# A change to a kernel

A Trainium2 kernel in raw Bass. Each change is traced through the code before it is run; then its result is given, and at the end why.

## The inputs

From the reference program:

~~~python
D_MODEL = 2048
BATCH = 1
SEQ = 256
DEPTH = 2
MIX = D_MODEL
HALF = MIX // 2
HEAD_DIM = 128
N_HEADS = HALF // HEAD_DIM
POOL_WINDOWS = (2, 4, 8, 16)
POOL_GROUPS = len(POOL_WINDOWS)
POOL_GW = HALF // POOL_GROUPS
MOBA_BLOCK = 256
MOBA_TOPK = 3
MOBA_Q_CHUNK = 64
DSA_TOPK_MAX = 256
DSA_IDX_HEADS = 8
DSA_IDX_DIM = 64
DSA_Q_CHUNK = 128
CONV_WIDTH = 31
N_EVEN = (DEPTH + 1) // 2
N_ODD = DEPTH // 2
EVEN_WIDTHS = (HALF, HALF, HALF, HALF, MIX)
EVEN_IN = 4 * HALF + MIX
ODD_WIDTHS = (HALF, HALF, HALF, DSA_IDX_HEADS * DSA_IDX_DIM, DSA_IDX_HEADS, DSA_IDX_DIM, HALF, HALF, MIX)
ODD_IN = 5 * HALF + DSA_IDX_HEADS * DSA_IDX_DIM + DSA_IDX_HEADS + DSA_IDX_DIM + MIX
EPS = 1e-6
NEG_INF = -1e30
kernel_name = 'hybrid_pool_moba_dsa_conformer_trunk'
_drawn_inputs = setup_inputs
def setup_inputs(seed: int = 0) -> dict:
    key = jax.random.key(seed)
    ks = jax.random.split(key, 18)
    f32 = jnp.float32
    def nrm(k, shape, s):
        return jax.random.normal(k, shape, f32) * s
    return {
        'x': nrm(ks[0], (BATCH, SEQ, D_MODEL), 1.0),
        'c': nrm(ks[1], (BATCH, D_MODEL), 1.0),
        'norm_g': 1.0 + nrm(ks[2], (DEPTH, D_MODEL), 0.02),
        'ada_w': nrm(ks[3], (DEPTH, D_MODEL, 3 * D_MODEL), 0.5 * D_MODEL ** -0.5),
        'ada_b': nrm(ks[4], (DEPTH, 3 * D_MODEL), 0.02),
        'w_out': nrm(ks[5], (DEPTH, MIX, D_MODEL), MIX ** -0.5),
        'ev_w_in': nrm(ks[6], (N_EVEN, D_MODEL, EVEN_IN), D_MODEL ** -0.5),
        'pool_w': nrm(ks[7], (N_EVEN, POOL_GROUPS, POOL_GW, POOL_GW), POOL_GW ** -0.5),
        'pool_scale': 1.0 + nrm(ks[8], (N_EVEN, HALF), 0.1),
        'moba_qn': 1.0 + nrm(ks[9], (N_EVEN, HEAD_DIM), 0.02),
        'moba_kn': 1.0 + nrm(ks[10], (N_EVEN, HEAD_DIM), 0.02),
        'od_w_in': nrm(ks[11], (N_ODD, D_MODEL, ODD_IN), D_MODEL ** -0.5),
        'dsa_qn': 1.0 + nrm(ks[12], (N_ODD, HEAD_DIM), 0.02),
        'dsa_kn': 1.0 + nrm(ks[13], (N_ODD, HEAD_DIM), 0.02),
        'conv_w': nrm(ks[14], (N_ODD, CONV_WIDTH, HALF), CONV_WIDTH ** -0.5),
        'conv_b': nrm(ks[15], (N_ODD, HALF), 0.02),
        'conv_ln_g': 1.0 + nrm(ks[16], (N_ODD, HALF), 0.02),
        'conv_ln_b': nrm(ks[17], (N_ODD, HALF), 0.02),
    }
def setup_inputs(seed=0):
    import zlib
    import numpy as np
    out = dict(_drawn_inputs(seed))
    spreads = {}
    factors = {'norm_g': 5.089,
     'ada_b': 2.986,
     'pool_scale': 3.602,
     'moba_qn': 8.0,
     'moba_kn': 8.0,
     'dsa_qn': 8.0,
     'dsa_kn': 8.0,
     'conv_b': 8.0,
     'conv_ln_g': 8.0,
     'conv_ln_b': 8.0}
    for name, (base, spread) in spreads.items():
        noise = np.random.default_rng([zlib.crc32(name.encode()), seed]).standard_normal(out[name].shape)
        drawn = base * np.exp(spread * noise) if base else spread * noise
        out[name] = __import__('jax').numpy.asarray(drawn.astype(out[name].dtype))
    for name, factor in factors.items():
        out[name] = (out[name] * factor).astype(out[name].dtype)
    return out
~~~

## The kernel

This version passes the check below. Parts that the changes do not touch are left out, as marked.

~~~python
from contextlib import ExitStack
import concourse.bass as bass
from concourse import mybir
F32 = mybir.dt.float32
F32R = mybir.dt.float32r
ALU = mybir.AluOpType
ACT = mybir.ActivationFunctionType
AX_X = mybir.AxisListType.X
P = 128
D_MODEL = 2048
SEQ = 256
HALF = D_MODEL // 2
KC = D_MODEL // P
HC = HALF // P
QT = SEQ // P
# ... lines 16 to 19 left out
IDX_HEADS = 8
IDX_DIM = 64
CONV_WIDTH = 31
PAD = CONV_WIDTH - 1
KEYS = P + SEQ
U0, Q0, V0, G0, O0 = 0, 8, 24, 32, 48
AB1, QI1, KW1, Q1, V1, G1, O1 = 64, 80, 84, 85, 101, 109, 125
N_SLABS = 141
AHEAD = 2
K0, K1 = Q0 + 8, Q1 + 8
PIECE = 1024
UNITS = D_MODEL // P
GROUP = 4
# ... lines 33 to 43 stand in the diff
def wide_done(i):
    return 2 * (i + 1) + 4
C_C = 0
C_NORM = C_C + KC
C_ADAB = C_NORM + 2 * KC
C_PSC = C_ADAB + len(PIECES) * HC
C_QK = C_PSC + HC
C_CW = C_QK + 4
C_CB = C_CW + HC * CONV_WIDTH
# ... lines 53 to 58 stand in the diff
    first = 4 * UNITS
    for w0, w1, rate in UNIT_RATES:
# ... lines 61 to 67 left out
    for w0, w1, taps in ((72, 86, 7), (86, 94, 8), (94, 98, 3), (98, 101, 8), (101, 102, 4), (102, 104, 7),
                         (104, 106, 4), (106, 110, 6)):
# ... lines 70 to 75 left out
def build(nc, xT, params, pool_w, w_slabs, ada_units, x1_dram, outT):
    ctx = ExitStack()
    with ctx:
        def sb(name, shape, dt=F32):
            return ctx.enter_context(nc.sbuf_tensor(name, shape, dt))
        def sem(name):
            return ctx.enter_context(nc.semaphore(name))
        raw = sb("raw", [P, 4, 8, P])
# ... lines 84 to 90 stand in the diff
            pre = early.enter_context(nc.sbuf_tensor("pre", [P, RING - 4, PIECE], F32))
        both_g = sb("both_g", [P, KC, 2, SEQ], F32R)
        ghi, glo = both_g[:, :, 0, :], both_g[:, :, 1, :]
        X = sb("X", [P, KC, SEQ])
        V = sb("V", [P, QT, HALF])
        Y = sb("Y", [P, HC, SEQ])
        U = sb("U", [P, HC, PAD + SEQ])
        T = sb("T", [P, 2, SEQ])
        SG = sb("SG", [P, 2, SEQ])
        SP = sb("SP", [P, 2, KEYS])
# ... lines 101 to 105 left out
        ident = sb("ident", [P, P])
        ones = sb("ones", [P, P])
        QI = sb("QI", [P, IDX_HEADS // 2, SEQ])
        KW = sb("KW", [P, SEQ])
        KI = sb("KI", [P, SEQ])
        par = sb("par", [P, N_PAR])
        cact = sb("cact", [P, KC])
# ... lines 113 to 118 stand in the diff
        nm = sb("nm", [P, 2, QT])
        ls = sb("ls", [P, 2, QT])
# ... lines 121 to 128 left out
        psum = [ctx.enter_context(nc.psum_tensor(f"bank{i}", [P, 512], F32)) for i in range(8)]
        Z, S, PT, O, M, XB = psum[0:2], psum[2:4], psum[4], psum[5], psum[6], psum[7]
# ... lines 131 to 137 left out
        x_in = [sem(f"x_in{i}") for i in range(2)]
        raw_in = [sem(f"raw_in{i}") for i in range(4)]
        wide_in = [sem(f"wide_in{i}") for i in range(4)]
        ada_in = [sem(f"ada_in{i}") for i in range(RING)]
        hi_done = sem("hi_done")
        lo_done = sem("lo_done")
# ... lines 144 to 152 stand in the diff
        pool_self = sem("pool_self")
        dve_seq = sem("dve_seq")
# ... lines 155 to 163 left out
        q_read = sem("q_read")
# ... lines 165 to 169 left out
        qk_stat = sem("qk_stat")
# ... lines 171 to 174 left out
        gain_ready = sem("gain_ready")
# ... lines 176 to 182 left out
        pv_done, o_copied = sem("pv_done"), sem("o_copied")
# ... lines 184 to 192 left out
        def run(eng, w0, w1, step):
            with eng.Fori(0, (w1 - w0) // 2) as t:
                step(w0, t)
                step(w0 + 1, t)
            if (w1 - w0) % 2:
                step(w1 - 1, None)
        def now(w, t):
            return w if t is None else w + 2 * t
        def unit_slot(n):
            return n % RING if n < FIRST else n % 4
        def unit_uses(n, t):
            uses = n // RING + 1 if n < FIRST else -(-FIRST // RING) + (n - FIRST) // 4 + 1
            return uses if t is None else uses + t
        def unit_at(n):
            slot = unit_slot(n)
            return ada[:, slot, :] if slot < 4 else pre[:, slot - 4, :]
# ... lines 209 to 213 left out
        def x_written(eng, layer, count):
            last = (O0, O1)[layer] + count - 1
# ... lines 216 to 222 stand in the diff
            return w // 2 if t is None else w // 2 + t
        def wide_tiles(i):
# ... lines 225 to 227 left out
        def load_wide(eng, i):
            if i >= 4:
# ... lines 230 to 237 stand in the diff
                if w >= UNSPLIT + 2:
                    eng.wait_ge(lo_done, 2 * now(w, t) + half + 1)
                elif not half:
                    eng.wait_ge(pe_half, wide_done(w - 4))
# ... lines 242 to 252 left out
        def _(sp):
            sp.sem_inc(lo_done, 4 + 2 * UNSPLIT)
            sp.sem_inc(ada_done, 4)
            sp.dma_start(par[:], params).then_inc(par_in, 16)
            def load_units(n, count, t):
                for u in range(count):
                    unit = n + u if t is None else n + u + 4 * t
                    if n >= FIRST:
                        sp.wait_ge(ada_done, unit + 1)
                    elif unit >= RING:
# ... lines 263 to 301 stand in the diff
                    run(sp, w0, w1, step)
            for j in range(KC - 4, KC):
                w = O1 + j
                sp.wait_ge(z_free[w % 2], w // 2 + 2)
                sp.dma_start(outT[:, j:j + 1, :], X[:, j:j + 1, :]).then_inc(last_store, 16)
            sp.wait_ge(last_store, 4 * 16)
        @block.gpsimd
        def _(pool):
            n = [0]
            def own(ins):
# ... lines 312 to 319 stand in the diff
            pool.affine_select(out=ident[:], in_=ident[:], compare_op=ALU.not_equal, fill=1.0, base=0,
                               pattern=[[-1, P]], channel_multiplier=1).then_inc(const, 1)
            pool.memset(U[:, :, 0:PAD], 0.0).then_inc(const, 1)
            pool.iota(rc[:], pattern=[[1, 16]], base=1, channel_multiplier=0,
                      allow_small_or_imprecise_dtypes=True).then_inc(const, 1)
            for c0, c1, q0 in ((0, P, 0), (P, KEYS, P)):
                own(pool.iota(D[:, c0:c1], pattern=[[1, c1 - c0]], base=-q0, channel_multiplier=-1,
# ... lines 327 to 335 stand in the diff
                own(pool.partition_all_reduce(squared, squared, P, bass.bass_isa.ReduceOp.add))
                for q in range(QT):
                    pool.dma_start(qsum[:, q, w - Q1:w - Q1 + 1], squared[0:1, q * P:(q + 1) * P])\
                        .then_inc(q_sum[w % 2], 16)
            def slopes(layer, heads=range(HC)):
                mask = D if layer == 0 else MK
                for h in heads:
                    a = HC * layer + h
                    if a >= 2:
                        pool.wait_ge(s_added, a - 1)
                    pool.tensor_scalar(DS[:, a % 2, :], mask[:], 2.0 ** -(h + 1), None, ALU.mult)\
                        .then_inc(ds_ready, 1)
# ... lines 348 to 359 left out
            def add_square(j):
# ... lines 361 to 365 left out
                pool.sem_inc(stat_done, 1)
            def store_x(layer, m):
# ... lines 368 to 385 stand in the diff
            for c0, c1, q0 in ((0, P, 0), (P, KEYS, P)):
# ... lines 387 to 404 stand in the diff
                q_stats(w)
            pool.wait_ge(mask_ready, 1)
# ... lines 407 to 418 left out
        def _(act):
# ... lines 420 to 426 left out
            def hi(w, t, halves=(0, 1)):
                for half in halves:
                    slot = half_slot(w, half)
                    act.wait_ge(raw_in[slot], 16 * half_uses(w, half, t))
                    if w >= UNSPLIT + 2:
                        act.wait_ge(pe_half, 2 * now(w, t) + half + 1)
                    act.activation(whi[:, slot], raw[:, slot], ACT.Copy).then_inc(hi_done, 1)
# ... lines 434 to 438 left out
            def square_x(i, j):
                if i >= 2:
                    act.wait_ge(stat_done, i - 1)
                act.activation(T[:, i % 2, :], X[:, j, :], ACT.Square).then_inc(sq_done, 1)
            def full_h(chunks):
                for j in chunks:
                    col = shift_col(0, j)
                    act.wait_ge(xr_done, j + 1)
                    act.activation(X[:, j, :], X[:, j, :], ACT.Identity, bias=mod[:, col:col + 1])\
                       .then_inc(h_done, 1)
                    act.wait_ge(h_done, j + 1)
                    act.activation(hhi[:, j, :], X[:, j, :], ACT.Copy).then_inc(hhi_done, 1)
# ... lines 451 to 456 left out
            def step_qk(w, t, q0, kind, layer):
                hi(w + AHEAD, t)
                evict_qk(w, t, q0, kind, layer)
            def evict_qk(w, t, q0, kind, layer):
                product(w, t)
                gain = qgain[:, layer:layer + 1] if kind == "q" else 1.0
                act.activation(X[:, bass.ds(now(w, t) - q0, 1), :].rearrange("p a t -> p (a t)"),
                               Z[w % 2][:, 0:SEQ], ACT.Copy, scale=gain)
                if layer and w - q0 >= 2:
                    act.wait_ge(q_sum[w % 2], 16 * QT * ((w - q0) // 2))
                act.activation(T[:, w % 2, :], Z[w % 2][:, 0:SEQ], ACT.Square).then_inc(z_free[w % 2], 1)
# ... lines 468 to 504 left out
            def attend(layer, i):
# ... lines 506 to 526 left out
                if 0 <= i + 1 < HC:
                    col = C_QK + 2 * layer + 1
# ... lines 529 to 538 left out
            def pool_evict(g):
                act.wait_ge(pool_mm, g + 1)
                for o in range(2):
                    j = 2 * g + o
                    act.activation(Y[:, j, :], PT[:, o * SEQ:(o + 1) * SEQ], ACT.Copy,
                                   scale=par[:, C_PSC + j:C_PSC + j + 1]).then_inc(pool_out, 1)
# ... lines 545 to 547 left out
            act.activation(ctmp[:], par[:, C_C:C_C + KC], ACT.Exp, scale=-1.0).then_inc(cexp, 1)
            for l in range(2):
                own(act.activation(qgain[:, l:l + 1], par[:, C_QK + 2 * l:C_QK + 2 * l + 1], ACT.Copy,
                                   scale=float(P) ** -0.5))
# ... lines 552 to 593 stand in the diff
                    evict_v(w, V0, 0)
# ... lines 595 to 721 left out
        def _(pe):
# ... lines 723 to 725 left out
            def keep_warm(count, out=PT[:, 0:P]):
                for _ in range(count):
                    mm(out, ones[:], ident[:], start=True, stop=True)
# ... lines 729 to 765 left out
            def wide_chunk(layer, w0, c):
# ... lines 767 to 777 left out
                for s in range(count):
                    half, k = (count * c + s) // 8, (count * c + s) % 8
                    last = mm(wide(s), whi[:, half_slot(w0, half), k, :], hlo[:, c, :], start=False,
# ... lines 781 to 783 left out
            def unsplit_chunk(c):
                pe.wait_ge(h_done, c + 1)
                for s in range(WIDE[0]):
# ... lines 787 to 789 left out
                    last = mm(wide(s), wide_tiles(i)[:, k, :], X[:, c, :], start=(c == 0 and s % 2 == 0),
# ... lines 791 to 793 left out
            def slab_h(w, t):
                slab(w, t, hhi, hlo)
            def slab_g(w, t):
                slab(w, t, ghi, glo)
# ... lines 798 to 802 left out
            def x_stat(i, runtime=None):
                pe.wait_ge(sq_done, (i if runtime is None else runtime) + 1)
                by_token(M, T[:, i % 2, :], i % KC == 0, i % KC == KC - 1).then_inc(stat_done, 1)
            def spread_token(i):
                pe.wait_ge(diag_ready, i + 1)
# ... lines 808 to 835 stand in the diff
                pe.wait_ge(d_ready, g + 1)
# ... lines 837 to 868 left out
            def attend(layer, v0, w):
# ... lines 870 to 900 left out
                if 0 <= i - 2 < HC:
                    a, h = HC * layer + i - 2, i - 2
# ... lines 903 to 909 stand in the diff
                    mm(O[:, P:SEQ], V[:, 1, h * P:(h + 1) * P], PTs[:, a % 2, SEQ:KEYS],
                       start=False, stop=True).then_inc(pv_done, 1)
            def logits(hh):
                c, p0 = hh // 2, IDX_DIM * (hh % 2)
                keys = KW if p0 == 0 else KI
                if hh == 0:
                    pe.wait_ge(z_free[KW1 % 2], KW1 // 2 + 2)
# ... lines 917 to 921 left out
                mm(S[hh % 2][:, 0:P], QI[p0:p0 + IDX_DIM, c, 0:P], keys[p0:p0 + IDX_DIM, 0:P],
# ... lines 923 to 995 stand in the diff
                    slab_h(w, None)
# ... lines 997 to 1025 stand in the diff
            slab_h(85, None)
            pe.wait_ge(z_free[KW1 % 2], KW1 // 2 + 2)
# ... lines 1028 to 1037 left out
            for w in range(V1, 117):
# ... lines 1039 to 1048 left out
                if w == 110:
                    pe.wait_ge(conv_seq, N_TAPS)
                    for j in range(HC):
                        ins = mm(XB[:, 0:SEQ], ones[:], Y[:, j, :], start=(j == 0), stop=(j == HC - 1))
# ... lines 1053 to 1065 stand in the diff
            def seq(ins):
                n[0] += 1
                ins.then_inc(dve_seq, 1)
            def settle():
                dve.wait_ge(dve_seq, n[0])
            def lo(w, t, halves=(0, 1)):
                for half in halves:
                    s = half_slot(w, half)
# ... lines 1074 to 1112 stand in the diff
                scales = mod[:, p * HC + 4 * h0:p * HC + 4 * h1].rearrange("p (h c) -> p h c", c=4)[:, :, 0:2]
                out, gain = (a.rearrange("p (h c) -> p h c", c=2) for a in (
                    hgain[:, j:j + 2 * (h1 - h0)], par[:, col:col + 2 * (h1 - h0)]))
                return dve.scalar_tensor_tensor(out, scales, 1.0, gain, ALU.add, ALU.mult)
            def make_gain(layer, g, h0=0):
                dve.wait_ge(mod_done, H_PIECE[layer][g] + 1)
                gain_cols(layer, g, h0, 2).then_inc(gain_ready, 1)
# ... lines 1120 to 1137 left out
            def token_diag():
                for q in range(QT):
# ... lines 1140 to 1147 stand in the diff
                dve.scalar_tensor_tensor(X[:, j, :], X[:, j, :], hgain[:, j:j + 1], factors,
                                         ALU.mult, ALU.mult).then_inc(xr_done, 1)
            def lower_h(layer, j):
                col = shift_col(layer, j)
# ... lines 1152 to 1200 left out
            def pool_branch(g):
# ... lines 1202 to 1218 left out
                for c in range(2):
                    ins = dve.tensor_tensor(d[:, c, 0:win], src[:, c, 16:16 + win], u[:, c, 16:16 + win],
# ... lines 1221 to 1225 left out
            def attend(layer, i):
                if 0 <= i < HC:
# ... lines 1228 to 1232 left out
                    for q, (c0, c1) in enumerate(((0, P), (P, KEYS))):
                        ins = dve.scalar_tensor_tensor(SP[:, a % 2, c0:c1], S[a % 2][:, c0:c1],
# ... lines 1235 to 1264 left out
            def conv(w):
                for j, k in plan.get(w, ()):
# ... lines 1267 to 1271 left out
                    else:
                        dve.wait_ge(conv_seq, taps[0] - 1)
                        ins = dve.scalar_tensor_tensor(Y[:, j, :], U[:, j, k:k + SEQ], par[:, wcol:wcol + 1],
# ... lines 1275 to 1278 left out
            seq(dve.tensor_scalar(ctmp[:], ctmp[:], 1.0, None, ALU.add))
            settle()
# ... lines 1281 to 1357 stand in the diff
                divide(layer, i - 1)
                if w == v0:
                    if layer:
                        for home in range(2):
                            dve.wait_ge(q_sum[home], 16 * QT * HC // 2)
                    else:
                        dve.wait_ge(qk_stat, HC)
# ... lines 1365 to 1368 left out
                    dve.sem_inc(rr_ready, 1)
# ... lines 1370 to 1372 left out
                if w > g0:
                    split_gated(w - 1, None, g0, layer)
# ... lines 1375 to 1382 stand in the diff
                    plain(w, t)
                    split_gated(w - 1, t, g0, layer)
# ... lines 1385 to 1392 stand in the diff
                    last = w + AHEAD >= N_SLABS
                    if not last:
# ... lines 1395 to 1401 left out
            dve.wait_ge(mod_done, GATE[0] + 1)
            dve.wait_ge(xr_in[0], 16)
            step_o(O0, 0)(48, None)
# ... lines 1405 to 1411 stand in the diff
            dve.wait_ge(mod_done, GATE[0] + 2)
# ... lines 1413 to 1426 left out
            rsqrt(2, QT, M[:, 0:QT], D_MODEL)
# ... lines 1428 to 1434 stand in the diff
            units(64, None)
            make_h(1, range(4, 8))
            lo(66, None)
            units(65, None)
            lo(67, None)
# ... lines 1440 to 1448 stand in the diff
            units(68, None)
# ... lines 1450 to 1535 left out
            split_gated(O1 - 1, None, G1, 1)
# ... lines 1537 to 1547 stand in the diff
                else:
                    step_o(O1, 1)(w0, None)
# ... lines 1550 to 1554 left out
def kernel(**inputs):
# ... lines 1556 to 1561 left out
    def cols(v):
# ... lines 1563 to 1578 left out
    def wide(first):
        return first.transpose(2, 0, 1, 3).reshape(len(first), KC, P, P).transpose(0, 2, 1, 3)
# ... lines 1581 to 1583 left out
    def piece(a, kind, layer, n):
        if kind == "gate":
            return a[layer][..., 2 * D_MODEL + PIECE * n:2 * D_MODEL + PIECE * (n + 1)]
        parts = []
# ... lines 1588 to 1598 stand in the diff
           cols(inputs["dsa_qn"]), cols(inputs["dsa_kn"]),
# ... lines 1600 to 1617 left out
~~~

## The check

Each version is built for the chip and then run in the instruction-level simulator with its race detector on. The run must end, and the outputs must be finite and agree with the reference within bounds. A version can fail by a data race, a semaphore race, a deadlock, NaN or inf, wrong values, a read of memory that it has not written, or a refusal by the build. The simulator fills memory that was never written with NaN and refuses most reads of bytes that still belong to an earlier tile.

## Change 1, to the kernel above

~~~diff
--- before.py
+++ after.py
@@ -33,11 +33,12 @@
 FIRST = 4 * UNITS
 PIECES = [("h", 0, 0), ("h", 0, 1), ("h", 0, 2), ("h", 0, 3), ("h", 1, 0), ("h", 1, 1), ("gate", 0, 0),
           ("gate", 0, 1), ("h", 1, 2), ("h", 1, 3), ("gate", 1, 0), ("gate", 1, 1)]
-UNIT_RATES = ((10, 34, 2), (34, 37, 1), (37, 38, 2), (38, 43, 1), (43, 44, 2), (44, 46, 1), (46, 57, 2),
-              (57, 58, 1), (58, 61, 2), (61, 62, 1), (62, 70, 1), (70, 72, 2), (110, 111, 2), (112, 113, 2), (115, 117, 1), (121, 125, 1), (125, 132, 2))
+UNIT_RATES = ((14, 34, 2), (34, 37, 1), (37, 39, 2), (39, 40, 1), (40, 41, 2), (41, 42, 1), (42, 45, 2), (45, 46, 1),
+              (46, 62, 2), (62, 70, 1), (70, 72, 2), (110, 111, 2), (112, 113, 2), (115, 117, 1), (119, 125, 1),
+              (125, 132, 2))
 H_PIECE = {0: (0, 1, 2, 3), 1: (4, 5, 8, 9)}
 GATE = {0: 6, 1: 10}
-WIDE = (12, 8)
+WIDE = (16, 8)
 UNSPLIT = WIDE[0]
 RING = 12
 TILES = KC
@@ -53,6 +54,12 @@
 C_LG = C_CB + HC
 C_LB = C_LG + HC
 N_PAR = C_LB + HC
+def unit_part(unit):
+    p, u = unit // UNITS, unit % UNITS
+    if unit < FIRST:
+        q = u // 4
+        return HC * p + 4 * (q // 2) + q % 2 + 2 * (u % 2), u % 4 // 2
+    return HC * p + u // 2, u % 2
 def shift_col(layer, j):
     return HC * H_PIECE[layer][j // GROUP] + 4 * (j % GROUP // 2) + 2 + j % 2
 def units_at(w):
@@ -84,7 +91,7 @@
         whi = sb("whi", [P, 4, 8, P], F32R)
         wlo = sb("wlo", [P, 4, 8, P], F32R)
         ada = sb("ada", [P, 4, PIECE])
-        acc = sb("acc", [P, 2, PIECE])
+        crow = sb("crow", [P, D_MODEL])
         hhi = sb("hhi", [P, KC, SEQ], F32R)
         hlo = sb("hlo", [P, KC, SEQ], F32R)
         with ExitStack() as early:
@@ -113,6 +120,7 @@
         tab = sb("tab", [P, 1])
         ctmp = sb("ctmp", [P, KC])
         mod = sb("mod", [P, len(PIECES) * HC])
+        part = sb("part", [P, len(PIECES) * HC])
         hgain = sb("hgain", [P, KC])
         st = sb("st", [P, 5, 2 * KC])
         rr = sb("rr", [P, 2 * KC])
@@ -144,9 +152,7 @@
         pe_half = sem("pe_half")
         z_free = [sem(f"z_free{i}") for i in range(2)]
         ada_done = sem("ada_done")
-        acc_zero = sem("acc_zero")
-        mod_sum = sem("mod_sum")
-        half_sum = sem("half_sum")
+        c_diag, c_mm, c_row = sem("c_diag"), sem("c_mm"), sem("c_row")
         mod_done = sem("mod_done")
         cexp = sem("cexp")
         const = sem("const")
@@ -216,7 +222,13 @@
             for w in (last - 1, last):
                 eng.wait_ge(z_free[w % 2], w // 2 + 2)
         def wide(s):
-            return (Z[0], Z[1], S[0], S[1], PT, XB)[s // 2][:, s % 2 * SEQ:(s % 2 + 1) * SEQ]
+            return (Z[0], Z[1], S[0], S[1], PT, XB, M, O)[s // 2][:, s % 2 * SEQ:(s % 2 + 1) * SEQ]
+        def wide_head(n):
+            return (4, 5, 0, 1, 2, 3, 6, 7)[n]
+        def wide_square(n):
+            return (QI[:, n, :] if n < 4 else T[:, n - 4, :]) if n < 6 else (KW, KI)[n - 6][:]
+        def c_part(k):
+            return U[:, k // 2, PAD + P * (k % 2):PAD + P * (k % 2 + 1)]
         def flat(ap):
             return ap.rearrange("p a t -> p (a t)")
         def bank_uses(w, t):
@@ -230,8 +242,6 @@
                 eng.wait_ge(pe_half, wide_done(i - 4))
             eng.dma_start(wide_tiles(i), w_slabs[i:i + 1].rearrange("a p k n -> p (a k) n"))\
                .then_inc(wide_in[i % 4], 16)
-        def sums(p, j):
-            return M if p < 2 and j >= HC // 2 else O
         def load_slab(eng, w, t):
             for half in range(2):
                 slot = half_slot(w, half)
@@ -263,39 +273,19 @@
                         sp.wait_ge(ada_done, unit - RING + 5)
                     sp.dma_start(unit_at(n + u), ada_units[bass.ds(unit, 1)].rearrange("a p n -> p (a n)"))\
                       .then_inc(ada_in[unit_slot(n + u)], 16)
-            def load_halves(p, first, last):
-                for n in range(first, last):
-                    unit, half, u = UNITS * p + n, n // 8, n % 8
-                    sp.wait_ge(ada_done, unit - RING + 5)
-                    sp.dma_start(unit_at(unit).rearrange("p (a n) -> p a n", a=2),
-                                 ada_units[UNITS * p + 2 * u:UNITS * p + 2 * u + 2, :,
-                                           PIECE // 2 * half:PIECE // 2 * (half + 1)]
-                                 .rearrange("a p n -> p a n")).then_inc(ada_in[unit_slot(unit)], 16)
-            load_units(0, 4, None)
-            for part in range(2):
-                sp.dma_start(X[:, HC * part:HC * (part + 1), :], xT[:, HC * part:HC * (part + 1), :])\
-                  .then_inc(x_in[part], 16)
-            load_units(4, UNITS - 4, None)
-            load_wide(sp, 0)
-            load_units(UNITS, 3, None)
-            load_wide(sp, 1)
-            load_units(UNITS + 3, 4, None)
-            load_wide(sp, 2)
-            load_units(UNITS + 7, 9, None)
-            load_wide(sp, 3)
-            for i, first, last in ((4, 0, 3), (5, 3, 8), (6, 8, 11), (7, 11, 13), (8, 13, 16)):
-                load_halves(2, first, last)
-                load_wide(sp, i)
-            for i, first, last in ((9, 0, 8), (10, 8, 12), (11, 12, 16)):
-                load_units(3 * UNITS + first, last - first, None)
-                load_wide(sp, i)
+            for half in range(2):
+                sp.dma_start(X[:, HC * half:HC * (half + 1), :], xT[:, HC * half:HC * (half + 1), :])\
+                  .then_inc(x_in[half], 16)
+            for c in range(KC):
+                load_units(4 * c, 4, None)
+                load_wide(sp, c)
             def step(w, t):
                 load_slab(sp, w + AHEAD, t)
                 load_units(*units_at(w), t)
-            for w0, w1 in ((10, 14), (14, 22), (22, 34), (34, 48), (48, 62), (62, 72),
+            for w0, w1 in ((14, 16), (16, 22), (22, 34), (34, 48), (48, 62), (62, 72),
                            (72, 91), (91, 99), (99, 110), (110, 125), (125, 131),
                            (131, 132), (132, N_SLABS - AHEAD)):
-                if w0 in (10, 34, 48, 62, 110, 131):
+                if w0 in (14, 34, 48, 62, 110, 131):
                     for w in range(w0, w1):
                         step(w, None)
                 else:
@@ -312,8 +302,6 @@
                 n[0] += 1
                 ins.then_inc(pool_self, 1)
                 pool.wait_ge(pool_self, n[0])
-            pool.memset(acc[:, 0, :], 0.0).then_inc(acc_zero, 1)
-            pool.memset(acc[:, 1, :], 0.0).then_inc(acc_zero, 1)
             pool.memset(tab[:], 1.0).then_inc(const, 1)
             pool.memset(ones[:], 1.0).then_inc(const, 1)
             own(pool.memset(ident[:], 0.0))
@@ -327,9 +315,6 @@
                               allow_small_or_imprecise_dtypes=True))
                 own(pool.affine_select(out=D[:, c0:c1], in_=D[:, c0:c1], compare_op=ALU.is_ge, fill=-BIG,
                                        base=q0, pattern=[[-1, c1 - c0]], channel_multiplier=1))
-            def clear(piece):
-                pool.wait_ge(mod_sum, piece - 1)
-                pool.memset(acc[:, piece % 2, :], 0.0).then_inc(acc_zero, 1)
             def q_stats(w):
                 squared = T[:, w % 2, :]
                 pool.wait_ge(z_free[w % 2], w // 2 + 2)
@@ -368,18 +353,11 @@
                 x_written(pool, layer, 4 * (m + 1))
                 pool.dma_start((x1_dram if layer == 0 else outT)[:, 4 * m:4 * m + 4, :],
                                X[:, 4 * m:4 * m + 4, :]).then_inc(store[m], 16)
-            clear(2)
-            clear(3)
-            clear(4)
-            clear(5)
             pool.wait_ge(pe_half, wide_done(UNSPLIT - 2))
             pool.dma_start(PW, pool_w).then_inc(pw_in, 16)
-            clear(6)
             load_x(0, 0)
             load_x(0, 1)
-            slopes(0, range(0, 2))
-            clear(7)
-            slopes(0, range(2, HC))
+            slopes(0)
             load_x(0, 2)
             load_x(0, 3)
             own(pool.memset(PTs[:, 0, :], 0.0))
@@ -387,18 +365,14 @@
                 pool.affine_select(out=PTs[:, 0, c0:c1], in_=PTs[:, 0, c0:c1], compare_op=ALU.is_ge,
                                    fill=NEG_INF, base=q0, pattern=[[-1, c1 - c0]],
                                    channel_multiplier=1).then_inc(cm_ready, 1)
-            clear(8)
             pool.wait_ge(pt_done, HC)
             add_square(0)
             add_square(1)
-            clear(9)
             for m in range(3):
                 for j in range(4 * m + 2, 4 * m + 6):
                     add_square(j)
                 store_x(0, m)
-            clear(10)
             store_x(0, 3)
-            clear(11)
             pool.wait_ge(z_free[KW1 % 2], KW1 // 2 + 2)
             pool.dma_start(KI[IDX_DIM:2 * IDX_DIM, :], KW[0:IDX_DIM, :]).then_inc(ki_in, 16)
             for w in range(Q1, K1):
@@ -552,42 +526,45 @@
             act.activation(lnh[:], par[:, C_LG:C_LG + 2 * HC], ACT.Copy, scale=0.5).then_inc(act_seq, 1)
             n[0] += 1
             act.wait_ge(const, 1)
+            act.wait_ge(x_in[0], 16)
+            square_x(0, 0)
+            square_x(1, 1)
+            for b in range(4):
+                act.wait_ge(c_mm, b + 1)
+                act.activation(crow[:, 512 * b:512 * (b + 1)], (Z[0], Z[1], S[0], S[1])[b][:], ACT.Copy)\
+                   .then_inc(c_row, 1)
             warm(ACT.Sqrt)
-            for j in range(KC):
-                if j % HC == 0:
-                    act.wait_ge(x_in[j // HC], 16)
+            for j in range(2, KC):
+                if j == HC:
+                    act.wait_ge(x_in[1], 16)
                 square_x(j, j)
             root(0, QT)
             act.wait_ge(spread, 1)
             act.activation(DS[:, 0, 0:SEQ], XB[:, 0:SEQ], ACT.Copy).then_inc(r_copied, 1)
-            full_h(range(0, 14))
-            hi(12, None)
-            full_h(range(14, KC))
-            act.wait_ge(pe_half, 2 * WIDE[0] + 4)
+            full_h(range(KC))
+            hi(UNSPLIT, None)
+            act.wait_ge(pe_half, wide_done(UNSPLIT - 1))
             act.wait_ge(hlo_done, KC)
-            for s in range(8):
+            def evict_u(s):
                 read = act.activation(U[:, s, PAD:PAD + SEQ], wide(s), ACT.Copy)
                 if s < 4:
-                    read.then_inc(z_free[s // 2], 3)
+                    read.then_inc(z_free[s // 2], UNSPLIT // 4)
                 else:
                     read.then_inc(s_read, 1)
-                if s == 1:
-                    hi(13, None)
-            for i in range(4):
+            for s in range(4):
+                evict_u(s)
+            hi(UNSPLIT + 1, None)
+            for s in range(4, 8):
+                evict_u(s)
+            for n in range(HC):
+                i = wide_head(n)
                 act.activation(X[:, i, :], wide(8 + i), ACT.Copy, scale=qgain[:, 0:1])
-                act.activation((T, SG)[i // 2][:, i % 2, :], wide(8 + i), ACT.Square).then_inc(q_read, 1)
-            hi(14, None)
-            act.wait_ge(qk_stat, 4)
-            evict_qk(12, None, Q0, "q", 0)
-            step_qk(13, None, Q0, "q", 0)
-            step_qk(14, None, Q0, "q", 0)
-            pool_evict(0)
-            step_qk(15, None, Q0, "q", 0)
+                act.activation(wide_square(n), wide(8 + i), ACT.Square).then_inc(q_read, 1)
             for w in range(K0, V0):
                 hi(w + AHEAD, None)
                 evict_k(w, K0)
-                if w < K0 + 2:
-                    pool_evict(w - K0 + 1)
+                if w in (17, 19, 21):
+                    pool_evict((w - 17) // 2)
             for w in range(V0, G0 + 5):
                 hi(w + AHEAD, None)
                 if w < G0:
@@ -808,28 +785,14 @@
                 for q in range(QT):
                     ins = mm(XB[:, q * P:(q + 1) * P], ones[:], KD[:, q, :], start=True, stop=True)
                 ins.then_inc(spread, 1)
-            def reduce_part(p, j, half=False):
-                if j == 0 and not half:
-                    pe.wait_ge(ada_done, UNITS * (p + 1) + 4)
-                    if p >= 1:
-                        pe.wait_ge(mod_done, p)
-                    if p >= 6:
-                        pe.wait_ge(o_copied, HC if p < 10 else 2 * HC)
-                ins = mm(sums(p, j)[:, j:j + 1], acc[:, p % 2, j * P:(j + 1) * P], ones[:, 0:1], start=True, stop=True)
-                if j == HC - 1:
-                    ins.then_inc(mod_sum, 1)
-                return ins
-            def reduce_piece(p):
-                for j in range(HC):
-                    reduce_part(p, j)
-            def with_piece(p):
-                return lambda c: c < HC and reduce_part(p, c)
-            def qk_stats(w, t, q0):
-                pe.wait_ge(z_free[w % 2], bank_uses(w, t) + 2)
-                for q in range(QT):
-                    ins = mm(M[:, bass.ds(q * KC + now(w, t) - q0, 1)], T[:, w % 2, q * P:(q + 1) * P],
-                             ones[:, 0:1], start=True, stop=True)
-                ins.then_inc(qk_stat, 1)
+            def wide_stats(first, last):
+                pe.wait_ge(q_read, last)
+                for n in range(first, last):
+                    i = wide_head(n)
+                    for q in range(QT):
+                        ins = mm(M[:, q * KC + i:q * KC + i + 1], wide_square(n)[:, q * P:(q + 1) * P],
+                                 ones[:, 0:1], start=True, stop=True)
+                    ins.then_inc(qk_stat, 1)
             def pool_product(g):
                 if g == 0:
                     pe.wait_ge(pw_in, 16)
@@ -903,7 +866,6 @@
                     pe.wait_ge(pt_copied, a + 1)
                     b = (v0 + h // 2) % 2
                     pe.wait_ge(z_free[b], (v0 + 1 - b) // 2 + 1 + 2 * (h // 4 + 1))
-                    pe.wait_ge(mod_done, 6 if layer == 0 else 10)
                     if a:
                         pe.wait_ge(o_copied, a)
                     mm(O[:, 0:SEQ], V[:, 0, h * P:(h + 1) * P], PTs[:, a % 2, 0:SEQ], start=True, stop=False)
@@ -923,73 +885,27 @@
                    start=True, stop=True)
                 mm(S[hh % 2][:, P:KEYS], QI[p0:p0 + IDX_DIM, c, P:SEQ], keys[p0:p0 + IDX_DIM, :],
                    start=True, stop=True).then_inc(logit, 1)
-            pe.wait_ge(const, 3)
+            for b in range(4):
+                pe.wait_ge(c_diag, 4 * (b + 1))
+                for k in range(4):
+                    ins = mm((Z[0], Z[1], S[0], S[1])[b][:, P * k:P * (k + 1)], ones[:], c_part(4 * b + k),
+                             start=True, stop=True)
+                ins.then_inc(c_mm, 1)
             for i in range(KC):
                 x_stat(i)
             spread_token(0)
-            def warm_until(units, last):
-                for u in range(units, last + 1):
-                    pe.wait_ge(ada_done, u + 4)
-                    keep_warm(4, O[:, SEQ:SEQ + P])
-            halved = (2, 3)
-            def reduce_half(p, half):
-                pe.wait_ge(ada_done, UNITS * p + 8 * (half + 1) + 4 if p in halved else UNITS * (p + 1) + 4)
-                if not half and p:
-                    pe.wait_ge(mod_done, p)
-                for j in range(4 * half, 4 * half + 4):
-                    ins = reduce_part(p, j, half=True)
-                if not half:
-                    ins.then_inc(half_sum, 1)
-            for c in range(12):
-                p = c // GROUP
-                if c % GROUP == 0 and p not in halved:
-                    if p:
-                        warm_until(UNITS + 13, UNITS + 15)
-                    else:
-                        warm_until(11, 15)
-                    reduce_half(p, 0)
-                    reduce_half(p, 1)
-                if c % GROUP == GROUP - 1 and p + 1 in halved:
-                    reduce_half(p + 1, 0)
-                if c % GROUP == 1 and p in halved:
-                    reduce_half(p, 1)
+            keep_warm(10)
+            for c in range(KC):
                 unsplit_chunk(c)
-            unsplit_chunk(12)
-            unsplit_chunk(13)
-            pe.wait_ge(ada_done, UNITS * 4 + 4)
-            for j in range(4, HC):
-                reduce_part(3, j)
-            keep_warm(6, M[:, 0:P])
-            unsplit_chunk(14)
-            unsplit_chunk(15)
-            def slab_stat(q0):
-                def step(w, t):
-                    slab_h(w, t)
-                    qk_stats(w - 1, t, q0)
-                return step
-            slab_h(12, None)
-            for i in range(4):
-                pe.wait_ge(q_read, i + 1)
-                for q in range(QT):
-                    ins = mm(M[:, q * KC + i:q * KC + i + 1], (T, SG)[i // 2][:, i % 2, q * P:(q + 1) * P],
-                             ones[:, 0:1], start=True, stop=True)
-                ins.then_inc(qk_stat, 1)
-            slab_h(13, None)
-            qk_stats(12, None, Q0)
-            slab_stat(Q0)(14, None)
-            pool_product(0)
-            slab_stat(Q0)(15, None)
             for w in range(K0, V0):
                 slab_v(w, K0, keys=True)
-                if w == K0:
-                    qk_stats(w - 1, None, Q0)
-                if w < K0 + 2:
-                    pool_product(w - K0 + 1)
-                if w == 20:
-                    reduce_piece(4)
+                if w == 17:
+                    wide_stats(0, 4)
+                if w == 18:
+                    wide_stats(4, HC)
+                if w in (17, 19, 21):
+                    pool_product((w - 17) // 2)
             for w in range(V0, G0 + 5):
-                if w == V0 + 4:
-                    reduce_piece(5)
                 if w < G0:
                     slab_v(w, V0)
                 else:
@@ -997,29 +913,20 @@
                 if w == V0:
                     pool_product(3)
                 attend(0, V0, w)
-            run(pe, 37, 42, slab_h)
-            slab(42, None, hhi, hlo, between=with_piece(6))
-            run(pe, 43, O0, slab_h)
+            run(pe, 37, O0, slab_h)
             pe.wait_ge(glo_done, KC - 2)
             slab(48, None, ghi, glo, KC)
-            slab_g(49, None)
-            slab(50, None, ghi, glo, between=with_piece(7))
-            run(pe, 51, AB1, slab_g)
+            run(pe, 49, AB1, slab_g)
             pe.wait_ge(stat_done, 2 * KC - 2)
             by_token(M, squares, True, False)
             x_stat(2 * KC - 2)
-            for j in range(4):
-                reduce_part(8, j)
+            keep_warm(3)
             x_stat(2 * KC - 1)
-            for j in range(4, HC):
-                reduce_part(8, j)
-            keep_warm(4)
+            keep_warm(7)
             spread_token(1)
             keep_warm(6)
             pe.wait_ge(s_added, HC)
             for c in range(KC):
-                if c == 2 * GROUP:
-                    reduce_piece(9)
                 wide_chunk(1, AB1, c)
             run(pe, AB1 + WIDE[1], KW1, slab_h)
             slab_h(KW1, None)
@@ -1053,13 +960,10 @@
                     ins.then_inc(mean_mm, 1)
                 if w == 114:
                     spread_token(2)
-            run(pe, 117, 124, slab_h)
-            slab(124, None, hhi, hlo, between=with_piece(10))
+            run(pe, 117, O1, slab_h)
             pe.wait_ge(glo_done, 2 * KC - 2)
             slab_both(125, None, 2 * KC)
-            run(pe, 126, 133, slab_both)
-            slab_both(133, None, between=with_piece(11))
-            run(pe, 134, N_SLABS, slab_both)
+            run(pe, 126, N_SLABS, slab_both)
         @block.vector
         def _(dve):
             n = [0]
@@ -1074,39 +978,38 @@
                     dve.wait_ge(hi_done, 2 * now(w, t) + half + 1)
                     dve.tensor_tensor(wlo[:, s], raw[:, s], whi[:, s].bitcast(F32), ALU.subtract)\
                         .then_inc(lo_done, 1)
-            def add_units(first, count, t):
-                for u in range(count):
-                    unit = first + u if t is None else first + u + 4 * t
-                    p = first // UNITS
-                    k = unit - UNITS * p
-                    dve.wait_ge(ada_in[unit_slot(first + u)], 16 * unit_uses(first + u, t))
-                    dve.wait_ge(ada_done, unit + 4)
-                    dve.scalar_tensor_tensor(acc[:, p % 2, :], unit_at(first + u), cact[:, bass.ds(k, 1)],
-                                             acc[:, p % 2, :], ALU.mult, ALU.add).then_inc(ada_done, 1)
+            def multiply(unit):
+                col, half = unit_part(unit)
+                data = unit_at(unit)
+                dve.wait_ge(ada_in[unit_slot(unit)], 16 * unit_uses(unit, None))
+                dve.scalar_tensor_tensor(data, data, 1.0, crow[:, PIECE * half:PIECE * (half + 1)], ALU.mult, ALU.mult,
+                                         accum_out=(mod, part)[half][:, col:col + 1]).then_inc(ada_done, 1)
+            def finish(p):
+                cols = slice(HC * p, HC * (p + 1))
+                dve.wait_ge(ada_done, UNITS * (p + 1) + 4)
+                seq(dve.tensor_tensor(mod[:, cols], mod[:, cols], part[:, cols], ALU.add))
+                settle()
+                dve.tensor_tensor(mod[:, cols], mod[:, cols], par[:, C_ADAB + HC * p:C_ADAB + HC * (p + 1)], ALU.add)\
+                   .then_inc(mod_done, 1)
             def units(w, t):
                 first, count = units_at(w)
-                if count:
-                    if t is None and first % UNITS == 0:
-                        dve.wait_ge(acc_zero, first // UNITS + 1)
-                    add_units(first, count, t)
-            def half_units(first, count):
-                for unit in range(first, first + count):
-                    u, p, half = unit % UNITS, unit // UNITS, PIECE // 2
-                    out = acc[:, p % 2, PIECE // 2 * (u // 8):PIECE // 2 * (u // 8 + 1)]
-                    k = 2 * (u % 8)
-                    dve.wait_ge(ada_in[unit_slot(unit)], 16 * unit_uses(unit, None))
-                    dve.wait_ge(ada_done, unit + 4)
-                    seq(dve.scalar_tensor_tensor(out, unit_at(unit)[:, 0:half], cact[:, k:k + 1], out,
-                                                 ALU.mult, ALU.add))
-                    settle()
-                    dve.scalar_tensor_tensor(out, unit_at(unit)[:, half:], cact[:, k + 1:k + 2], out,
-                                             ALU.mult, ALU.add).then_inc(ada_done, 1)
-            def keep_cols(p, c0, c1):
-                return dve.tensor_tensor(mod[:, p * HC + c0:p * HC + c1], sums(p, c0)[:, c0:c1],
-                                         par[:, C_ADAB + p * HC + c0:C_ADAB + p * HC + c1], ALU.add)
-            def keep_piece(p, first=0):
-                dve.wait_ge(mod_sum, p + 1)
-                keep_cols(p, first, HC).then_inc(mod_done, 1)
+                for unit in range(first, first + count) if count else ():
+                    multiply(unit)
+                    if unit % UNITS == UNITS - 1:
+                        finish(unit // UNITS)
+            def finish_chunk(j):
+                p, q = j // GROUP, j % GROUP
+                col = HC * p + 4 * (q // 2) + q % 2
+                both, b_cols = slice(col, col + 3, 2), slice(C_ADAB + col, C_ADAB + col + 3, 2)
+                dve.wait_ge(ada_done, 4 * (j + 1) + 4)
+                seq(dve.tensor_tensor(mod[:, both], mod[:, both], part[:, both], ALU.add))
+                settle()
+                seq(dve.tensor_tensor(mod[:, both], mod[:, both], par[:, b_cols], ALU.add))
+                settle()
+                seq(dve.scalar_tensor_tensor(hgain[:, j:j + 1], mod[:, col:col + 1], 1.0,
+                                             par[:, C_NORM + j:C_NORM + j + 1], ALU.add, ALU.mult))
+                settle()
+                norm_x(0, j)
             def gain_cols(layer, g, h0, h1):
                 p, j = H_PIECE[layer][g], GROUP * g + 2 * h0
                 col = C_NORM + KC * layer + j
@@ -1140,8 +1043,8 @@
                     ins = dve.tensor_scalar(KD[:, q, :], ident[:], rr[:, q:q + 1], None, ALU.mult)
                 ins.then_inc(diag_ready, 1)
             def norm_x(layer, j):
-                if layer or j % GROUP >= 2:
-                    dve.wait_ge(gain_ready, 4 * layer + j // GROUP + 1)
+                if layer:
+                    dve.wait_ge(gain_ready, j // GROUP + 1)
                 if layer and j % 4 == 0:
                     dve.wait_ge(store[j // 4], 16)
                 factors = (DS[:, 0, 0:SEQ], XB[:, 0:SEQ])[layer]
@@ -1281,77 +1184,54 @@
             seq(dve.reciprocal(ctmp[:], ctmp[:]))
             settle()
             seq(dve.tensor_tensor(cact[:], ctmp[:], par[:, C_C:C_C + KC], ALU.mult))
+            settle()
+            dve.wait_ge(const, 3)
+            for k in range(KC):
+                dve.tensor_scalar(c_part(k), ident[:], cact[:, k:k + 1], None, ALU.mult).then_inc(c_diag, 1)
             dve.wait_ge(const, 5)
             seq(dve.reciprocal(rc[:], rc[:]))
-            settle()
-            def first_half(p):
-                dve.wait_ge(half_sum, p + 1)
-                seq(keep_cols(p, 0, 4))
-                settle()
-                seq(gain_cols(0, p, 0, 1))
-                settle()
-                norm_x(0, GROUP * p)
-                norm_x(0, GROUP * p + 1)
-            def second_half(p):
-                keep_piece(p, first=4)
-                make_gain(0, p, h0=1)
-                norm_x(0, GROUP * p + 2)
-                norm_x(0, GROUP * p + 3)
-            dve.wait_ge(acc_zero, 1)
-            add_units(0, 11, None)
+            dve.wait_ge(c_row, 2)
+            multiply(0)
+            multiply(1)
+            dve.wait_ge(c_row, 4)
+            for unit in range(2, 11):
+                multiply(unit)
             dve.wait_ge(stat_done, KC)
             rsqrt(0, QT, M[:, 0:QT], D_MODEL)
             token_diag()
-            add_units(11, 5, None)
+            multiply(11)
             dve.wait_ge(r_copied, 1)
-            first_half(0)
-            second_half(0)
-            dve.wait_ge(acc_zero, 2)
-            add_units(UNITS, 16, None)
-            dve.wait_ge(acc_zero, 3)
-            first_half(1)
-            second_half(1)
-            half_units(2 * UNITS, 8)
-            half_units(2 * UNITS + 8, 1)
-            first_half(2)
-            half_units(2 * UNITS + 9, 7)
-            dve.wait_ge(acc_zero, 4)
-            half_units(48, 1)
-            second_half(2)
-            half_units(49, 7)
-            half_units(56, 1)
-            for j in range(6):
+            for j in range(3):
+                finish_chunk(j)
+            for j in range(3, KC):
+                for unit in range(4 * j, 4 * j + 4):
+                    multiply(unit)
+                finish_chunk(j)
+                lower_h(0, j - 3)
+            dve.sem_inc(mod_done, 4)
+            for j in range(KC - 3, KC):
                 lower_h(0, j)
-            first_half(3)
-            half_units(57, 7)
-            second_half(3)
-            for j in range(6, 14):
-                lower_h(0, j)
-            lower_h(0, 14)
-            lower_h(0, 15)
             def plain(w, t):
                 lo(w + AHEAD, t, (0,))
                 units(w, t)
                 lo(w + AHEAD, t, (1,))
-            plain(10, None)
-            plain(11, None)
-            plain(12, None)
+            plain(14, None)
+            plain(15, None)
+            plain(16, None)
             dve.wait_ge(z_free[0], WIDE[0] // 2 + 1)
             pool_branch(0)
-            plain(13, None)
+            plain(17, None)
+            plain(18, None)
             dve.wait_ge(z_free[1], WIDE[0] // 2 + 1)
             pool_branch(1)
-            run(dve, 14, 16, plain)
-            plain(16, None)
+            plain(19, None)
+            plain(20, None)
             dve.wait_ge(s_read, 4)
             pool_branch(2)
-            plain(17, None)
+            plain(21, None)
             pool_branch(3)
-            dve.wait_ge(acc_zero, 6)
-            run(dve, 18, 20, plain)
-            run(dve, 20, 22, plain)
-            keep_piece(4)
-            run(dve, 22, V0, plain)
+            plain(22, None)
+            plain(23, None)
             def attention_step(w, v0, g0, layer, more=None):
                 i = w - v0 - 3
                 lo(w + AHEAD, None, (0,))
@@ -1375,8 +1255,6 @@
                 if w >= g0:
                     gate(w, None, g0, layer)
             for w in range(V0, G0 + 5):
-                if w == V0 + 5:
-                    keep_piece(5)
                 attention_step(w, V0, G0, 0)
             def step_g(g0, layer):
                 def step(w, t):
@@ -1385,8 +1263,6 @@
                     gate(w, t, g0, layer)
                 return step
             for w in range(37, O0):
-                if w == 43:
-                    keep_piece(6)
                 step_g(G0, 0)(w, None)
             def step_o(o0, layer):
                 def step(w, t):
@@ -1405,7 +1281,6 @@
             step_o(O0, 0)(49, None)
             step_o(O0, 0)(50, None)
             step_o(O0, 0)(51, None)
-            keep_piece(7)
             dve.wait_ge(xr_in[1], 16)
             for w in range(52, 56):
                 step_o(O0, 0)(w, None)
@@ -1428,7 +1303,6 @@
             token_diag()
             dve.wait_ge(spread, 2)
             make_h(1, range(0, 4))
-            keep_piece(8)
             make_gain(1, 2)
             lo(65, None, (1,))
             units(63, None)
@@ -1440,9 +1314,8 @@
             units(66, None)
             make_h(1, range(8, 12))
             lo(68, None)
-            keep_piece(9)
+            units(67, None)
             make_gain(1, 3)
-            units(67, None)
             lo(69, None)
             make_h(1, range(12, 14))
             lo(70, None)
@@ -1537,11 +1410,8 @@
             for half in range(2):
                 w0 = O1 + HC * half
                 dve.wait_ge(xr_in[2 * half], 32)
-                if not half:
-                    keep_piece(10)
                 if half:
                     lo(w0 + AHEAD, None)
-                    keep_piece(11)
                 dve.wait_ge(mod_done, GATE[1] + half + 1)
                 if half:
                     add_x(w0, None, O1, 1)
@@ -1588,11 +1458,12 @@
         for at in (GROUP * P * n, GROUP * P * n + 2 * P):
             parts += [a[layer][..., D_MODEL + at:D_MODEL + at + 2 * P], a[layer][..., at:at + 2 * P]]
         return np.concatenate(parts, axis=-1)
-    def two_rows(units):
-        return units.reshape(UNITS // 2, 2, P, 2, PIECE // 2).transpose(3, 0, 2, 1, 4).reshape(UNITS, P, PIECE)
-    pieces = [piece(inputs["ada_w"], *which).reshape(UNITS, P, PIECE) for which in PIECES]
-    pieces[3] = two_rows(pieces[3])
-    ada_units = np.concatenate(pieces)
+    def by_chunk(w):
+        return w.reshape(2, PIECE, 2, 2, 2, P).transpose(2, 4, 0, 3, 5, 1).reshape(UNITS, P, PIECE)
+    def by_column(w):
+        return w.reshape(2, PIECE, HC, P).transpose(2, 0, 3, 1).reshape(UNITS, P, PIECE)
+    pieces = [piece(inputs["ada_w"], *which).reshape(D_MODEL, PIECE) for which in PIECES]
+    ada_units = np.concatenate([(by_chunk if i < 4 else by_column)(w) for i, w in enumerate(pieces)])
     params = np.concatenate(
         [cols(inputs["c"]), cols(inputs["norm_g"])] + [cols(piece(inputs["ada_b"], *which)) for which in PIECES]
         + [cols(inputs["pool_scale"]), cols(inputs["moba_qn"]), cols(inputs["moba_kn"]),
~~~

### Trace

1. The hunks, in order.
   - Constants: UNIT_RATES, `WIDE = (16, 8)`, so UNSPLIT is 16.
   - New `unit_part`.
   - SBUF: `acc` is replaced by `crow` (both 8 KiB); `part` is added (96 columns, 384 bytes).
   - Semaphores: acc_zero, mod_sum, half_sum go; c_diag, c_mm, c_row come.
   - Helpers: `wide` gains M and O; `wide_head`, `wide_square`, `c_part`.
   - SP: x first, then four units and one wide tile per chunk.
   - Pool: every `clear` goes; `slopes(0)` is one call.
   - ACT: copies crow, evicts all eight query heads from the wide pass.
   - PE: c broadcast, `wide_stats`; reductions go.
   - DVE: `multiply`, `finish`, `finish_chunk`; loops unrolled; keep_piece goes.
   - Host: `by_chunk`, `by_column`.

2. Do the rates cover all units? 64 come before w=14. (14,34,2) reaches 104, then 107, 111, 112, 114, 115, 121, 122; (46,62,2) reaches 154; 162, 166, 168, 170, 172, 178, and (125,132,2) reaches 192. That is 12 pieces of 16.

3. Is each piece finished before its wait? Piece 6 ends at unit 111, w=39, before w=48. Piece 7 ends at 127, w=48, before the wait for 8 that follows w=55. Piece 9 ends at 159, and w=67 issues it; `units(67, None)` was moved ahead of `make_gain(1, 3)`, which waits mod_done 10. Piece 10 ends at 175, w=122, before 125. Piece 11 ends at w=131, before w0=133. `dve.sem_inc(mod_done, 4)` supplies the first four counts on the same engine.

4. Host layout against `unit_part`. `by_chunk` puts axes (q//2, q%2, half, kind, P, PIECE), so unit u is 8(q//2)+4(q%2)+2half+kind. `unit_part` gives column 4(q//2)+q%2+2(u%2) and half u%4//2: the same, with scale at col and shift at col+2, as `shift_col` reads. `by_column` gives 2·col+half, matching `u // 2, u % 2`.

5. c broadcast. DVE waits const 3 (tab, ones, ident) and writes diagonals into U past PAD; the concurrent `pool.memset(U[:, :, 0:PAD])` touches other bytes. PE waits c_diag 4, 8, 12, 16 and writes Z0, Z1, S0, S1; each product starts and stops, so clearing the bank's bits harms nothing. ACT waits c_mm b+1. Units 0 and 1 use half 0, columns 0 to 1023, under `c_row, 2`; unit 2 comes after `c_row, 4`. U is next written by evict_u, after pe_half. Is `accum_out` a sum for this instruction? The Trainium skill says an accumulator output acts as a second instruction but not which reduction the call selects; nothing printed contradicts a sum.

6. Slot counts. Unit 12 waits ada_done 5, so unit 0 is finished; unit 64 waits 65, so unit 60 is finished. `multiply` writes in place, and its increment releases the slot. `finish_chunk(2)` waits 16, which is 12 units plus 4. With j=3, units 12 to 15 are multiplied first; with j=15, units 60 to 63. Could SP lock? At chunk c, load_wide waits for chunk c-4, whose units are already loaded. No cycle there.

7. Gains. Layer 0 no longer increments gain_ready, and `norm_x` waits `j // GROUP + 1` only for layer 1. The counts agree.

8. Loops over units: `units` ignores t now. The printed DVE `run` calls over plain were unrolled. The tails of the step_o loops are left out; no printed call passes a runtime t where units remain.

9. M and O in the wide pass. M held the x statistics; `spread_token(0)` waits diag_ready, after rsqrt read M. At eviction the head order is 4, 5, 0, 1, 2, 3, 6, 7. `wide_stats(0, 4)` writes M after q_read 4, so heads 4 and 5 (bank M) and 0 and 1 (PT) are already read. pool_product(0) follows on PE and may take PT. `wide_stats(4, HC)` waits q_read 8, before attention uses O.

10. z_free: four evictions, each incrementing by `UNSPLIT // 4` = 4, give 8 per bank. The old 6 for w=12 becomes 8 for w=16, and DVE waits `WIDE[0] // 2 + 1` = 9, consistent with the same base.

11. Square scratch: heads 2 and 3 of the order use QI, and n=4, 5 use T[:, 0] and T[:, 1], read by PE after slab 18. Does evict_k at w=16 or 17 write T? Its body is left out. Apart from these squares, KW, KI and QI are used in the printed code only for layer 1.

12. Pool after the clears. Formerly `clear(6)` waited mod_sum 5, from w=20, before load_x and slopes. Now the printed wait is `wide_done(UNSPLIT - 2)` = 34, chunk 14. `slopes` writes `DS[:, 0, :]` for a=0 with no wait of its own, and `norm_x(0, 15)` reads DS[:, 0, 0:SEQ]. Chunk 14 implies only xr_done 15, so that wait does not order chunk 15's read. Between them stand `load_x(0, 0)` and `load_x(0, 1)`. Their body is left out; a wait there for its destination to fall free would order both. It cannot be settled from the printed lines, so it remains the main doubt.

13. The rest of Pool: load_x(0, 2) and the PTs memset still follow all of slopes, hence s_added 7. Later add_square waits pt_done.

14. Pool branches: pool_branch(0) follows plain(16), and PE needs it after slab 17, whose lo came from plain(15). Branch 1 follows plain(18) against slab 19, branch 2 plain(20) against 21, branch 3 plain(21) against 24. No engine waits behind itself. pool_evict at 17, 19, 21 matches pool_product.

15. SP loops: over (16,22) each pair of steps loads four units, so `+ 4 * t` and the slot modulo 4 hold. Static ranges cover the uneven rates. Both hi(16) and hi(17) keep the old relation to UNSPLIT, since 12 and 16 are both multiples of four.

16. Weighing: arithmetic, layouts, counts and banks all close. The riskiest new access is the DS write of slopes(0) against norm_x(0, 15); no printed line closes it by itself, and it rests on load_x's own waits. If it is open, the failure would be a data race. With every visible counter rebalanced, the forecast leans to a pass.

Verdict before the run: it passes the check (chance of passing: 66 in 100).

### Result

The version passed the check.

## Why change 1 passed

A near version failed with a data race:

~~~text
RaceCondition: Single-core race (core 0)
WRITE(raw) without proper synchronization with prior op WRITE(raw) that updates raw_in0 to 16, but this WRITE only waited on raw_in0 >= 0. Both are SDMA packets (numbered per (queue, engine) ring, over the whole run, in the order their producers registered them): prior is packets on HWDGE queue of SP (qSPDynamicHW) engines 0,1,2,3,4,5,6,7,8,9,10,11,12,13,14,15 (#83 on engine 0); current is packets on HWDGE queue of SP (qSPDynamicHW) engines 0,1,2,3,4,5,6,7,8,9,10,11,12,13,14,15 (#91 on engine 0): same ring (engine 0), but no packet from #83 up to (not including) #91 carries DMB or WB, and a bi [cut]
[cut]
~~~

From that version to this one:

~~~diff
--- before.py
+++ after.py
@@ -35,5 +35,5 @@
           ("gate", 0, 1), ("h", 1, 2), ("h", 1, 3), ("gate", 1, 0), ("gate", 1, 1)]
 UNIT_RATES = ((14, 34, 2), (34, 37, 1), (37, 39, 2), (39, 40, 1), (40, 41, 2), (41, 42, 1), (42, 45, 2), (45, 46, 1),
-              (46, 62, 2), (62, 70, 1), (70, 72, 2), (110, 111, 2), (112, 113, 2), (115, 117, 1), (121, 125, 1),
+              (46, 62, 2), (62, 70, 1), (70, 72, 2), (110, 111, 2), (112, 113, 2), (115, 117, 1), (119, 125, 1),
               (125, 132, 2))
 H_PIECE = {0: (0, 1, 2, 3), 1: (4, 5, 8, 9)}
@@ -283,8 +283,8 @@
                 load_slab(sp, w + AHEAD, t)
                 load_units(*units_at(w), t)
-            for w0, w1 in ((14, 22), (22, 34), (34, 48), (48, 62), (62, 72),
+            for w0, w1 in ((14, 16), (16, 22), (22, 34), (34, 48), (48, 62), (62, 72),
                            (72, 91), (91, 99), (99, 110), (110, 125), (125, 131),
                            (131, 132), (132, N_SLABS - AHEAD)):
-                if w0 in (34, 48, 62, 110, 131):
+                if w0 in (14, 34, 48, 62, 110, 131):
                     for w in range(w0, w1):
                         step(w, None)
~~~

The place most easily broken is `load_slab`, which picks its wait in Python: `if w >= UNSPLIT + 2` waits `lo_done`, otherwise half 0 waits the fixed count `wide_done(w - 4)`. Inside `run`'s hardware loop that choice is made once, from the first trip's `w`.

In the near version `(14, 22)` is a loop. Its two bodies call `load_slab` with `w` 16 and 17. Both are below 18, so the trips that load slabs 18, 20, 22 and 19, 21, 23 repeat a `pe_half` wait that was already met. Nothing then stands between slab 16's and slab 18's writes of the same `raw` slot. The message reports exactly that kind of pair: two SP writes of `raw`, the earlier raising `raw_in0` to 16, the later having waited on `raw_in0 >= 0`. Which slabs they are is likely, not named.

Here `(14, 16)` is unrolled through `w0 in (14, ...`, so slabs 16 and 17 take the fixed wait and the loop `(16, 22)` starts at slab 18. Slab 18's half 0 waits `lo_done` 37. The initial `sp.sem_inc(lo_done, 4 + 2 * UNSPLIT)` gives 36, so slab 16's half 0 must be split first. The old kernel, with UNSPLIT 12, had the same boundary at `(10, 14)`. The rule is from the code. The Trainium skill adds that a shared DMA queue does not order two writes.

The trace in hindsight. The forecast was right. Step 16 decided it, on rebalanced counters. Step 15 looked at `(16,22)` but only for unit slots; it never followed `load_slab`'s choice of wait, which is the place that the near version broke.

Step 13 is false: "hence s_added 7". The last head has a = 7 and `pool.wait_ge(s_added, a - 1)` waits for 6. Step 11 is short on QI: `wide_square` puts n = 0 to 3 there, not 2 and 3 alone.

Steps 11 and 12 rested on the left-out bodies of `evict_k` and `load_x`. Step 5 guessed that `accum_out` is a sum. The pass settles all three for the simulator: no race was reported on T or `DS[:, 0, :]`, and the values agree.

To carry over. When a pipeline's boundary constant moves in a kernel whose helpers choose waits by a Python test on the slab number, check that no runtime loop begins below the boundary and runs past it, since the loop keeps its first trip's choice.
